# A change to a kernel

A Trainium2 kernel in raw Bass. Each change is traced through the code before it is run; then its result is given, and at the end why.

## The inputs

From the reference program:

~~~python
D_MODEL = 1024
BATCH = 1
SEQ = 1024
DEPTH = 1
HEAD_DIM = 64
N_Q_HEADS = 8
N_KV_HEADS = 2
Q_PER_KV = N_Q_HEADS // N_KV_HEADS
ATTN_WIDTH = N_Q_HEADS * HEAD_DIM
KV_WIDTH = N_KV_HEADS * HEAD_DIM
WINDOW = 128
BLOCK = 128
ROPE_THETA = 500000.0
ROT_DIM = HEAD_DIM // 4
POOL_WINDOWS = (2, 4, 8, 16)
N_POOL_GROUPS = len(POOL_WINDOWS)
POOL_WIDTH = D_MODEL - ATTN_WIDTH
POOL_GROUP_WIDTH = POOL_WIDTH // N_POOL_GROUPS
MIX_WIDTH = ATTN_WIDTH + POOL_WIDTH
IN_PROJ_WIDTH = ATTN_WIDTH + 2 * KV_WIDTH + POOL_WIDTH
D_FF = 2816
FFN_RESIDUAL_WEIGHT = 0.5
LN_EPS = 1e-5
DEEPNORM_ALPHA = (2.0 * DEPTH) ** 0.25
DEEPNORM_BETA = (8.0 * DEPTH) ** -0.25
N_SUBLAYERS = 3
ADA_WIDTH = 3 * N_SUBLAYERS * D_MODEL
NEG_INF = -1e30
kernel_name = "hymba_swa_sink_multiscale_pool_macaron_deepnorm_adaln"
_drawn_inputs = setup_inputs
def setup_inputs(seed: int = 0) -> dict:
    key = jax.random.key(seed)
    ks = jax.random.split(key, 24)
    L, D = DEPTH, D_MODEL
    def nrm(k, shape, scale):
        return jax.random.normal(k, shape, jnp.float32) * scale
    v_cols = jnp.ones((IN_PROJ_WIDTH,), jnp.float32).at[
        ATTN_WIDTH + KV_WIDTH:ATTN_WIDTH + 2 * KV_WIDTH].set(DEEPNORM_BETA)
    return {
        "x": nrm(ks[0], (BATCH, SEQ, D), 1.0),
        "c": nrm(ks[1], (BATCH, D), 1.0),
        "w_ada": nrm(ks[2], (L, D, ADA_WIDTH), 0.1 * D ** -0.5),
        "b_ada": nrm(ks[3], (L, ADA_WIDTH), 0.01),
        "ffn1_w1": nrm(ks[4], (L, D, D_FF), D ** -0.5),
        "ffn1_w3": nrm(ks[5], (L, D, D_FF), D ** -0.5),
        "ffn1_w2": nrm(ks[6], (L, D_FF, D), DEEPNORM_BETA * D_FF ** -0.5),
        "ln1_g": 1.0 + nrm(ks[7], (L, D), 0.05),
        "ln1_b": nrm(ks[8], (L, D), 0.05),
        "w_in": nrm(ks[9], (L, D, IN_PROJ_WIDTH), D ** -0.5) * v_cols,
        "b_in": nrm(ks[10], (L, IN_PROJ_WIDTH), 0.01),
        "attn_sinks": nrm(ks[11], (L, N_Q_HEADS), 0.5),
        "w_pool": nrm(ks[12], (L, N_POOL_GROUPS, POOL_GROUP_WIDTH, POOL_GROUP_WIDTH), POOL_GROUP_WIDTH ** -0.5),
        "pool_scale": 1.0 + nrm(ks[13], (L, POOL_WIDTH), 0.1),
        "w_out": nrm(ks[14], (L, MIX_WIDTH, D), DEEPNORM_BETA * MIX_WIDTH ** -0.5),
        "b_out": nrm(ks[15], (L, D), 0.01),
        "ln2_g": 1.0 + nrm(ks[16], (L, D), 0.05),
        "ln2_b": nrm(ks[17], (L, D), 0.05),
        "ffn2_w1": nrm(ks[18], (L, D, D_FF), D ** -0.5),
        "ffn2_w3": nrm(ks[19], (L, D, D_FF), D ** -0.5),
        "ffn2_w2": nrm(ks[20], (L, D_FF, D), DEEPNORM_BETA * D_FF ** -0.5),
        "ln3_g": 1.0 + nrm(ks[21], (L, D), 0.05),
        "ln3_b": nrm(ks[22], (L, D), 0.05),
    }
def setup_inputs(seed=0):
    import zlib
    import numpy as np
    out = dict(_drawn_inputs(seed))
    spreads = {}
    factors = {'b_ada': 8.0, 'b_in': 21.408, 'attn_sinks': 30.059, 'b_out': 7.036}
    for name, (base, spread) in spreads.items():
        noise = np.random.default_rng([zlib.crc32(name.encode()), seed]).standard_normal(out[name].shape)
        drawn = base * np.exp(spread * noise) if base else spread * noise
        out[name] = __import__('jax').numpy.asarray(drawn.astype(out[name].dtype))
    for name, factor in factors.items():
        out[name] = (out[name] * factor).astype(out[name].dtype)
    return out
~~~

## The kernel

This version passes the check below. Parts that the changes do not touch are left out, as marked.

~~~python
import concourse.bass as bass
from concourse import mybir
from contextlib import ExitStack
P = 128
D = 1024
S = 1024
H = 512
KC = D // P
FF = 2816
ITER = FF // (2 * P)
HEAD = 64
NH = 8
WIN = (2, 4, 8, 16)
PAD = 16
ALPHA = 2.0 ** 0.25
EPS = 1e-5
# ... lines 17 to 21 left out
MIX0 = 2 * ITER
ADA_EARLY = 2
ADA_UNITS = NVEC - ADA_EARLY
V_BADA, V_LN, V_BOUT, V_BIN, V_PS = 0, 72, 120, 128, 138
NV = 142
C_A, C_B, C_AG, C_AB, C_GATE, C_N = 0, 8, 16, 24, 32, 40
# ... lines 28 to 32 left out
NZ = 10
OUT0 = 2 * NZ
OUT_DMAS = 3
def pair_dmas(n):
    if n < MIX0 or n >= PAIR0[1]:
        return 2
    m = 2 * (n - MIX0)
    if m < OUT0:
        return sum(Z_DMAS[Z_ORDER[m // NZ][m % NZ + j][0]] for j in range(2))
# ... lines 42 to 47 stand in the diff
def layer(nc, t, o_out):
    f32, f32r, u32 = mybir.dt.float32, mybir.dt.float32r, mybir.dt.uint32
    ALU, ACT, AX = mybir.AluOpType, mybir.ActivationFunctionType, mybir.AxisListType
# ... lines 51 to 60 left out
    u_hi = at("u_hi", [P, KC, S], f32r)
    u_lo = at("u_lo", [P, KC, S], f32r)
    acc = at("acc", [P, KC, S], f32)
    w_raw = [at(f"w_raw{s}", [P, 2, KC, P], f32) for s in range(2)]
    w_hi = [at(f"w_hi{s}", [P, 2, KC, P], f32r) for s in range(2)]
    w_lo = [at(f"w_lo{s}", [P, 2, KC, P], f32r) for s in range(2)]
    hid = at("hid", [P, 4, PAD + H], f32)
    scratch = at("scratch", [P, 3, D], f32)
    ident = at("ident", [P, P], f32)
    ones = at("ones", [P, P], f32)
    mean_w = at("mean_w", [P, P], f32)
    vec = at("vec", [P, NV], f32)
    mods = at("mods", [P, NVEC * KC], f32)
    coef = at("coef", [P, 4 * C_N], f32)
# ... lines 75 to 77 left out
    var_eps = small[:, 4:8]
# ... lines 79 to 110 left out
    with ctx:
        ps = ctx.enter_context(nc.psum_tensor("ps", [P, 8, H], f32))
        def sem(name):
            return ctx.enter_context(nc.semaphore(name))
# ... lines 115 to 125 left out
        ab_done, silu_ok, g_ok, gh_ok, gl_ok = (sem(n) for n in ("ab_done", "silu_ok", "g_ok", "gh_ok", "gl_ok"))
        f_done, f_used = sem("f_done"), sem("f_used")
        ada_tile = [sem("ada_tile0"), sem("ada_tile1")]
        ada_acc, ada_red = sem("ada_acc"), sem("ada_red")
        ln_sum, ln_mean, ln_cent, ln_sq, sq_used = (sem(n) for n in ("ln_sum", "ln_mean", "ln_cent", "ln_sq", "sq_used"))
        ln_var, ln_veps, ln_rstd, ln_diag, ln_bc, ln_t = (sem(n) for n in ("ln_var", "ln_veps", "ln_rstd", "ln_diag", "ln_bc", "ln_t"))
        u32_ok, uh_ok, ul_ok, acc_ok = (sem(n) for n in ("u32_ok", "uh_ok", "ul_ok", "acc_ok"))
        z_done, z_used, o_used = sem("z_done"), sem("z_used"), sem("o_used")
        sink_in, tab_in, rope_in, mask_ok, sink_ok = sem("sink_in"), sem("tab_in"), sem("rope_in"), sem("mask_ok"), sem("sink_ok")
        shuf_ok, rope_s, rope_c, rope_ok = sem("shuf_ok"), sem("rope_s"), sem("rope_c"), sem("rope_ok")
        v_t, v_ok = sem("v_t"), sem("v_ok")
        pad_ok, win_ok, diff_ok, carry_ok = sem("pad_ok"), sem("win_ok"), sem("diff_ok"), sem("carry_ok")
        pool_done, ph_ok, pl_ok = sem("pool_done"), sem("ph_ok"), sem("pl_ok")
# ... lines 139 to 145 stand in the diff
        def new_input(st, c):
            if st == 0:
                return acc[:, c, tok(1)]
            return x_u32[:, c % 2] if st == 1 else scratch[:, 1 + c % 2, 0:H]
# ... lines 150 to 152 left out
        def load_ffn_pair(sp, f, i, j):
            for a, w in enumerate((w1[f], w3[f])):
                src = w.rearrange("(k p) n -> p k n", p=P)[:, :, bass.ds(i * (2 * P) + j * P, P)]
                sp.dma_start(w_raw[j][:, a], src).then_inc(raw_in[j], 16)
        def load_w2(sp, f, i):
            src = w2[f].rearrange("(m j p) n -> m p j n", p=P, j=2)[bass.ds(i, 1)]
            sp.dma_start(w2_raw[:, :, :], src.rearrange("m p j n -> (m p) j n")).then_inc(w2_in, 16)
        def load_mix_pair(sp, n):
            for j in range(2):
                m = 2 * (n - MIX0) + j
                dst = w_raw[n % 2][:, j]
                if m < OUT0:
                    kind, c = Z_ORDER[m // NZ][m % NZ]
                    src = t["w_in"].rearrange("(k p) n -> p k n", p=P)
# ... lines 167 to 173 left out
                else:
                    col = (m - OUT0) % KC * P
                    wo = t["w_out"][:, col:col + P]
                    for a in range(2):
                        src = wo[a * 4 * HEAD:(a + 1) * 4 * HEAD].rearrange("(c d) n -> d c n", d=HEAD)
# ... lines 179 to 183 left out
        def _(sp):
# ... lines 185 to 210 left out
            for n in range(MIX0 + 2, PAIR0[1]):
                sp.wait_ge(wl_ok, n - 1)
                load_mix_pair(sp, n)
            for j in range(2):
                sp.wait_ge(wl_ok, PAIR0[1] + j - 1)
                load_ffn_pair(sp, 1, 0, j)
            sp.wait_ge(yl_ok, 16)
            sp.wait_ge(pl_ok, 8)
            load_w2(sp, 1, 0)
            with sp.Fori(0, ITER - 1) as i:
# ... lines 221 to 227 stand in the diff
                sp.wait_ge(stored[s], 16 * (2 * KC // 4))
        @block.gpsimd
        def _(pool):
            pool.memset(ident[:, :], 0.0).then_inc(small_ok, 1)
            pool.memset(ones[:, :], 1.0).then_inc(small_ok, 1)
            pool.memset(mean_w[:, :], 1.0 / D).then_inc(small_ok, 1)
# ... lines 234 to 271 left out
        def split_product(pe, out, w_h, w_l, x_h, x_l, start, stop):
            pe.matmul(out, w_h, x_h, start=start, stop=False)
            pe.matmul(out, w_h, x_l, start=False, stop=False)
# ... lines 275 to 295 stand in the diff
                    pe.wait_ge(w2l_ok, 2 * (ITER * f + i) + 2)
                for d in range(d0, d1):
                    above(pe, f_used, 2 * KC * (ITER * f + i) + KC * h + d - 1)
                    out = ps[:, 4 + d % 2]
                    for j in range(2):
                        mm = split_product(pe, out, w2_hi[:, j, d * P:(d + 1) * P], w2_lo[:, j, d * P:(d + 1) * P],
                                           g_hi[:, h, j], g_lo[:, h, j], j == 0, j == 1)
                    mm.then_inc(f_done, 1)
            def ada_reduce(i):
                pe.wait_ge(ada_acc, KC * i + KC)
                for c in range(KC):
# ... lines 307 to 313 stand in the diff
                for b in range(4):
                    mm = pe.matmul(ps[:, 7, b:b + 1], scratch[:, 0, H + b * P:H + (b + 1) * P], mean_w[:, 0:1], start=True, stop=True)
                mm.then_inc(ln_var, 1)
            def spread(s):
                pe.wait_ge(ln_diag, s + 1)
                pe.matmul(ps[:, 7], ones[:, :], scratch[:, 1, 0:H], start=True, stop=True).then_inc(ln_bc, 1)
            pe.wait_ge(const_ok, 1)
            pe.wait_ge(c_in, 16)
            pe.transpose(ps[:, 3, 0:KC], c_rows[:, :], ident[0:KC, 0:KC]).then_inc(c_tr, 1)
# ... lines 323 to 325 left out
            def x_transpose(r):
                h, c = r // KC, r % KC
                above(pe, ul_ok, r - 3)
                for b in range(4):
                    mm = pe.transpose(ps[:, 4 + r % 4, b * P:(b + 1) * P], x_nat[:, 4 * h + b, c * P:(c + 1) * P], ident[:, :])
                mm.then_inc(x_tr, 1)
            for v in (1, 0):
                pe.wait_ge(early_acc[v], KC)
                for c in range(KC):
                    mm = pe.matmul(ps[:, 3, v * KC + c:v * KC + c + 1], acc[:, v, c * P:(c + 1) * P], ones[:, 0:1], start=True, stop=True)
            mm.then_inc(mod0_ps, 1)
# ... lines 337 to 340 left out
            def ffn(f):
                if f == 0:
                    def more_x(r0, r1):
# ... lines 344 to 350 stand in the diff
                    up(0, 0, 1, 1)
                    ada_reduce(0)
# ... lines 353 to 362 stand in the diff
                def steady(i, ada):
                    up(f, i, 0, 0)
                    up(f, i, 1, 0)
                    down(f, i - 1, 1)
                    up(f, i, 0, 1)
# ... lines 368 to 374 left out
                with pe.Fori(ADA_UNITS if f == 0 else 1, ITER - 1) as i:
                    steady(i, False)
                i, s = ITER - 1, 4 * f
# ... lines 378 to 403 stand in the diff
                    mm = pe.transpose(ps[:, 4 + 2 * h, b * P:(b + 1) * P], v_tr[:, b * P:(b + 1) * P], ident[:, :])
                mm.then_inc(v_t, 1)
            def scores(n):
# ... lines 407 to 411 left out
                for c in range(4):
                    out = ps[:, 2 + c // 2, c % 2 * 2 * P:(c % 2 + 1) * 2 * P]
                    k0, out = (0, out[:, P:]) if b == 0 else ((b - 1) * P, out)
                    mm = pe.matmul(out, q_sb[rows, c, q0:q0 + P], k_sb[rows, k0:(b + 1) * P], start=True, stop=True)
                mm.then_inc(sc_done, 1)
            def transposes(n):
                pe.wait_ge(prob_ok, n + 1)
                for c in range(4):
                    mm = pe.transpose(ps[:, 4, c * P:(c + 1) * P], probs[:, c], ident[:, :])
                mm.then_inc(t_done, 1)
            def values(n):
# ... lines 423 to 426 left out
                mm = pe.matmul(ps[:, 5], v_sb[:, b], pt[:, 0], start=True, stop=(b == 0))
                if b > 0:
                    mm = pe.matmul(ps[:, 5], v_sb[:, b - 1], pt[:, 1], start=False, stop=True)
                mm.then_inc(pv_done, 1)
            def pool_mix(r):
                pe.wait_ge(diff_ok, r + 1)
                pe.wait_ge(tab_in, 32)
# ... lines 434 to 456 stand in the diff
                    v_transposes(1)
                if 1 <= s <= 8:
# ... lines 459 to 471 left out
                if s >= 1:
                    values(7 + s)
# ... lines 474 to 498 stand in the diff
        @block.scalar
        def _(act):
            def w_split(n, slot, landed, used):
                if used is not None:
                    act.wait_ge(*used)
                act.wait_ge(raw_in[slot], landed)
                act.activation(w_hi[slot][:, :, :, :], w_raw[slot][:, :, :, :], ACT.Copy).then_inc(wh_ok, 1)
            def w2_split(f, i):
                above(act, f_done, 2 * KC * (ITER * f + i))
                act.wait_ge(w2_in, 16 * (ITER * f + i + 1))
                for j in range(2):
                    act.activation(w2_hi[:, j], w2_raw[:, j], ACT.Copy).then_inc(w2h_ok, 1)
            def silu(f, i, j, h):
                e = 4 * (ITER * f + i) + 2 * h + j
                act.wait_ge(ab_done, 2 * e + 1)
                act.activation(hid[:, j, 0:H], ps[:, 2 * j], ACT.Silu).then_inc(silu_ok, 1)
            def gate_hi(f, i, j, h):
                e = 4 * (ITER * f + i) + 2 * h + j
# ... lines 517 to 543 stand in the diff
                    (1, 4, t["b_in"][:, 512:IN_W], 6), (1, 10, t["pool_scale"], 4)]
            for r, row, src, n in rows:
                act.dma_start(vec_rows[r][row:row + n, :], src.rearrange("a (n p) -> (a n) p", p=P)).then_inc(vec_in, 16)
            for a in range(2):
                src = t["b_in"][:, a * 256:(a + 1) * 256].rearrange("a (c d) -> (a c) d", d=HEAD)
                act.dma_start(vec_rows[1][0:4, a * HEAD:(a + 1) * HEAD], src).then_inc(vec_in, 16)
# ... lines 550 to 553 left out
            def ffn(f):
                st, s = 4 * f, 4 * f - 1
                last = ITER - 1
                if f == 0:
# ... lines 558 to 560 left out
                    for c in range(KC):
                        input_hi(1, c)
                        if c == 3:
                            silu(0, 0, 0, 0)
# ... lines 565 to 579 stand in the diff
                        gate_hi(f, i, j, 1)
                        w_split(None, j, raw_count(PAIR0[f] + j) + 32 * (i + 1),
                                (ab_done, 8 * (ITER * f + i) + 6 + 2 * j))
# ... lines 583 to 589 left out
                with act.Fori(1, last) as i:
                    steady(i)
                for j in range(2):
# ... lines 593 to 603 stand in the diff
                    w_split(MIX0 + 1, 1, raw_count(MIX0 + 1), (ab_done, 8 * last + 8))
            ffn(0)
            def next_pair(m):
                n = MIX0 + m // 2 + 2
                w_split(n, n % 2, raw_count(n), (z_done, m + 1))
            def drain(m):
                h = m // NZ
                kind, c = Z_ORDER[h][m % NZ]
                act.wait_ge(z_done, m + 1)
# ... lines 613 to 644 left out
            def attn_hi(n):
                b, rows = n // 2, slice(n % 2 * HEAD, (n % 2 + 1) * HEAD)
                act.wait_ge(pv_done, n + 1)
                act.activation(u_hi[rows, 0:4, b * P:(b + 1) * P], ps[rows, 5].rearrange("p (c q) -> p c q", c=4), ACT.Copy).then_inc(yh_ok, 1)
            def pool_hi(r):
                h, g = r // 4, r % 4
                act.wait_ge(pool_done, r + 1)
                act.activation(u_hi[:, 4 + g, tok(h)], ps[:, 7], ACT.Copy, scale=vec[:, V_PS + g:V_PS + g + 1]).then_inc(ph_ok, 1)
            for c in range(KC):
                input_hi(2, c)
# ... lines 655 to 660 stand in the diff
            next_pair(3)
            v_store(0)
# ... lines 663 to 669 left out
                    drain(7)
                    next_pair(7)
# ... lines 672 to 677 stand in the diff
                    exps(s)
                drain(NZ + s)
# ... lines 680 to 697 left out
            squares(2)
            next_pair(OUT0 + KC + 1)
            next_pair(OUT0 + KC + 3)
            for c in range(KC):
# ... lines 702 to 714 stand in the diff
            def w_low(slot, n):
                dve.wait_ge(wh_ok, n + 1)
                dve.tensor_tensor(w_lo[slot][:, :, :, :], w_raw[slot][:, :, :, :], w_hi[slot][:, :, :, :].bitcast(f),
                                  ALU.subtract).then_inc(wl_ok, 1)
            def w2_low(f_, i):
                for j in range(2):
                    dve.wait_ge(w2h_ok, 2 * (ITER * f_ + i) + j + 1)
                    dve.tensor_tensor(w2_lo[:, j], w2_raw[:, j], w2_hi[:, j].bitcast(f), ALU.subtract).then_inc(w2l_ok, 1)
            def gated(f_, i, j, h):
                e = 4 * (ITER * f_ + i) + 2 * h + j
                dve.wait_ge(silu_ok, e + 1)
                dve.wait_ge(ab_done, 2 * e + 2)
                above(dve, gl_ok, e - 1)
# ... lines 728 to 734 stand in the diff
                    dve.wait_ge(f_done, q + 1)
# ... lines 736 to 741 stand in the diff
                    above(dve, ada_red, i)
                    dve.tensor_scalar(scratch[:, 2], scratch[:, k % 2], c_act[:, k:k + 1], None, ALU.mult).then_inc(ada_acc, 1)
                else:
                    dve.wait_ge(ada_acc, KC * i + k)
                    dve.scalar_tensor_tensor(scratch[:, 2], scratch[:, k % 2], c_act[:, k:k + 1], scratch[:, 2],
                                             ALU.mult, ALU.add).then_inc(ada_acc, 1)
# ... lines 748 to 756 left out
            def coefs(st):
                cf = C_N * st
# ... lines 759 to 768 left out
                if st == 1:
                    bias = vec[:, V_BOUT:V_BOUT + KC]
                    coef_op(dve.tensor_tensor, small[:, 56:64], gate, bias, ALU.mult)
                    coef_op(dve.tensor_tensor, ab, ab, small[:, 56:64], ALU.add)
                else:
                    coef_op(dve.tensor_scalar, gate, gate, 0.5, None, ALU.mult)
# ... lines 775 to 830 stand in the diff
                    dve.wait_ge(ada_in[v * KC + k], 16)
                    if k == 0:
                        dve.tensor_scalar(acc[:, v], ada_sb[v][:, k], c_act[:, k:k + 1], None, ALU.mult).then_inc(early_acc[v], 1)
                    else:
                        dve.wait_ge(early_acc[v], k)
                        dve.scalar_tensor_tensor(acc[:, v], ada_sb[v][:, k], c_act[:, k:k + 1], acc[:, v],
                                                 ALU.mult, ALU.add).then_inc(early_acc[v], 1)
            dve.wait_ge(vec_t, 2)
            dve.tensor_copy(vec[:, :], ps[:, 2, 0:NV]).then_inc(vec_ok, 1)
# ... lines 840 to 847 left out
            def ffn(f_):
                last = ITER - 1
                if f_ == 0:
# ... lines 851 to 868 left out
                    ada_store(0)
                    dve.wait_ge(mod_ok, 2)
# ... lines 871 to 885 stand in the diff
                    if ada:
                        for k in range(6, KC):
                            ada_step(i, k)
                    gated(f_, i, 1, 1)
# ... lines 890 to 917 left out
                with dve.Fori(ADA_UNITS if f_ == 0 else 1, last) as i:
                    steady(i, False)
                s = 4 * f_
                gated(f_, last, 0, 0)
# ... lines 922 to 958 stand in the diff
                dve.wait_ge(rope_in, 32 * (h + 1))
                tmp = hid[:, r % 2, 0:H]
                above(dve, rope_ok, r - 1)
# ... lines 962 to 965 left out
                dve.tensor_tensor(tmp, tmp, rope[:, 1], ALU.mult).then_inc(rope_s, 1)
                dve.tensor_tensor(x, x, rope[:, 0], ALU.mult).then_inc(rope_c, 1)
# ... lines 968 to 976 left out
            def windows(r):
# ... lines 978 to 981 left out
                n, src = 1, x
# ... lines 983 to 1011 left out
            def softmax(n):
                kv = n % 2
                own = ps[:, 2:4].rearrange("p b (c k) -> p (b c) k", c=2)[:, :, P:2 * P]
# ... lines 1015 to 1035 left out
            def masked_t(n):
                dve.wait_ge(t_done, n + 1)
                above(dve, pv_done, n)
                for a in range(2):
                    dve.tensor_tensor(pt[:, a], ps[:, 4].rearrange("p (c q) -> p c q", c=4),
                                      own_t[:, a].unsqueeze(1).broadcast_to([P, 4, P]), ALU.mult).then_inc(pt_ok, 1)
            def attn_low(n):
                b, rows = n // 2, slice(n % 2 * HEAD, (n % 2 + 1) * HEAD)
                dve.wait_ge(yh_ok, n + 1)
                dve.tensor_tensor(u_lo[rows, 0:4, b * P:(b + 1) * P], ps[rows, 5].rearrange("p (c q) -> p c q", c=4),
                                  u_hi[rows, 0:4, b * P:(b + 1) * P].bitcast(f), ALU.subtract).then_inc(yl_ok, 1)
# ... lines 1047 to 1054 stand in the diff
            dve.wait_ge(f_used, 2 * KC * ITER)
            total(1)
            dve.memset(pool_in[:, :, 0:PAD], 0.0).then_inc(pad_ok, 1)
# ... lines 1058 to 1095 left out
            for s in range(9):
# ... lines 1097 to 1105 left out
                if s < 7 and s % 2 == 0:
                    next_pair(OUT0 + 1 + s)
                if s >= 5:
                    pool_low(s - 1)
                    if s < 8:
# ... lines 1111 to 1120 stand in the diff
            deviation(2)
            diagonal(2)
            out_residual(OUT0 + KC + 3)
            next_pair(OUT0 + KC + 3)
            input_chunks(4, 0, 3)
            out_residual(OUT0 + KC + 4)
            input_chunks(4, 3, 6)
            out_residual(OUT0 + KC + 5)
            next_pair(OUT0 + KC + 5)
            input_chunks(4, 6, KC)
# ... lines 1131 to 1144 stand in the diff
    import numpy as np
    rot = HEAD // 4
# ... lines 1147 to 1171 left out
~~~

## The check

Each version is built for the chip and then run in the instruction-level simulator with its race detector on. The run must end, and the outputs must be finite and agree with the reference within bounds. A version can fail by a data race, a semaphore race, a deadlock, NaN or inf, wrong values, a read of memory that it has not written, or a refusal by the build. The simulator fills memory that was never written with NaN and refuses most reads of bytes that still belong to an earlier tile. The race detector takes semaphore waits and drains, with what follows from them, as order. Queue order serves between TensorE's matmuls and transposes, except in the row-tile case below; on another engine it does not order a compute instruction's write after an earlier compute instruction's read, whatever the distance. It also counts as data races, when nothing orders them, two engines on one PSUM bank and 32-partition quadrant, reads included; two matmuls from different row tiles of one tiling mode into one bank and quadrant; and two Pool instructions in which different Q7 cores both read or both write the same 16 partitions, the cores being counted from each operand's start partition. A wait on an engine's compute instruction covers its earlier compute instructions. Most reads of SBUF or PSUM bytes last written under another tensor's name are refused, padding included.

## Change 1, to the kernel above

~~~diff
--- before.py
+++ after.py
@@ -42,6 +42,8 @@
     return 2 * OUT_DMAS
 def raw_count(n):
     return 16 * sum(pair_dmas(x) for x in range(n % 2, n + 1, 2))
+def sum_count(s):
+    return (KC - 1) * (s + 1) if s < 1 else (KC - 1) * s + 1
 def above(eng, sem, n):
     if not isinstance(n, int) or n > 0:
         eng.wait_ge(sem, n)
@@ -139,7 +141,8 @@
         sc_done, prev_ok, sel_ok, max_ok, neg_ok, sd_ok = (sem(n) for n in ("sc_done", "prev_ok", "sel_ok", "max_ok", "neg_ok", "sd_ok"))
         exp_ok, den_ok, rec_ok, prob_ok = sem("exp_ok"), sem("den_ok"), sem("rec_ok"), sem("prob_ok")
         t_done, pt_ok, pv_done, yh_ok, yl_ok = (sem(n) for n in ("t_done", "pt_ok", "pv_done", "yh_ok", "yl_ok"))
-        fin_ok, fin_t, fin_sb = sem("fin_ok"), sem("fin_t"), sem("fin_sb")
+        fin_ok, fin_t = sem("fin_ok"), sem("fin_t")
+        fin_sb = [sem("fin_sb0"), sem("fin_sb1")]
         stored = [sem(f"stored{i}") for i in range(4)]
         def tok(h):
             return slice(h * H, (h + 1) * H)
@@ -221,7 +224,7 @@
                 prefetch(1, i)
             for r in range(2 * KC):
                 h, c = r // KC, r % KC
-                sp.wait_ge(fin_sb, r + 1)
+                sp.wait_ge(fin_sb[r % 2], r // 2 + 1)
                 dst = o_out[h * H:(h + 1) * H, c * P:(c + 1) * P].rearrange("(b p) n -> p b n", p=P)
                 sp.dma_start(dst, w_raw[0][:, r % 4 // 2, 4 * (r % 2):4 * (r % 2) + 4]).then_inc(stored[r % 4], 16)
             for s in range(4):
@@ -275,21 +278,34 @@
             return pe.matmul(out, w_l, x_h, start=False, stop=stop)
         @block.tensor
         def _(pe):
-            def chunk_product(out, slot, a, h, stage=None):
+            def chunk_product(out, slot, a, h, inside=None):
                 for k in range(KC):
-                    if stage is not None:
-                        pe.wait_ge(ul_ok, KC * stage + k + 1)
                     mm = split_product(pe, out, w_hi[slot][:, a, k], w_lo[slot][:, a, k],
                                        u_hi[:, k, tok(h)], u_lo[:, k, tok(h)], k == 0, k == KC - 1)
+                    if inside and k in inside:
+                        inside[k]()
                 return mm
-            def up(f, i, j, h, stage=None, between=None):
+            def staged_product(out, slot, h, stage, done, inside=None):
+                for k in range(KC):
+                    pe.wait_ge(ul_ok, KC * stage + k + 1)
+                    for a in range(2):
+                        mm = split_product(pe, ps[:, out + a], w_hi[slot][:, a, k], w_lo[slot][:, a, k],
+                                           u_hi[:, k, tok(h)], u_lo[:, k, tok(h)], k == 0, k == KC - 1)
+                        if k == KC - 1:
+                            mm.then_inc(done, 1)
+                    if inside and k in inside:
+                        inside[k]()
+            def up(f, i, j, h, stage=None, between=None, inside=None):
                 e = 4 * (ITER * f + i) + 2 * h + j
                 pe.wait_ge(wl_ok, PAIR0[f] + 2 * i + j + 1)
                 above(pe, g_ok, e - 1)
-                chunk_product(ps[:, 2 * j], j, 0, h, stage).then_inc(ab_done, 1)
+                if stage is not None:
+                    staged_product(2 * j, j, h, stage, ab_done, inside)
+                    return
+                chunk_product(ps[:, 2 * j], j, 0, h).then_inc(ab_done, 1)
                 if between:
                     between()
-                chunk_product(ps[:, 2 * j + 1], j, 1, h).then_inc(ab_done, 1)
+                chunk_product(ps[:, 2 * j + 1], j, 1, h, inside).then_inc(ab_done, 1)
             def down(f, i, h, d0=0, d1=KC):
                 if d0 == 0:
                     pe.wait_ge(gl_ok, 4 * (ITER * f + i) + 2 * h + 2)
@@ -307,7 +323,7 @@
                     mm = pe.matmul(ps[:, 6, c:c + 1], scratch[:, 2, c * P:(c + 1) * P], ones[:, 0:1], start=True, stop=True)
                 mm.then_inc(ada_red, 1)
             def mean(s):
-                pe.wait_ge(ln_sum, s + 1)
+                pe.wait_ge(ln_sum, sum_count(s))
                 pe.matmul(ps[:, 6], mean_w[:, :], scratch[:, 0, 0:H], start=True, stop=True).then_inc(ln_mean, 1)
             def variance(s):
                 pe.wait_ge(sq_used, KC * (s + 1))
@@ -344,7 +360,8 @@
                         pe.wait_ge(x_in1, 16)
                         for r in range(r0, r1):
                             x_transpose(r)
-                    up(0, 0, 0, 0, stage=0, between=lambda: more_x(KC, KC + 4))
+                    up(0, 0, 0, 0, stage=0)
+                    more_x(KC, KC + 4)
                     up(0, 0, 1, 0, between=lambda: more_x(KC + 4, KC + 6))
                     more_x(KC + 6, 2 * KC)
                     up(0, 0, 0, 1, stage=1)
@@ -353,10 +370,8 @@
                     down(0, 0, 0)
                 else:
                     pe.wait_ge(o_used, 2 * KC)
-                    up(1, 0, 0, 0, stage=4)
-                    mean(3)
-                    up(1, 0, 1, 0, between=lambda: variance(3))
-                    spread(3)
+                    up(1, 0, 0, 0, stage=4, inside={0: lambda: mean(3)})
+                    up(1, 0, 1, 0, between=lambda: variance(3), inside={4: lambda: spread(3)})
                     down(1, 0, 0)
                     up(1, 0, 0, 1, stage=5)
                     up(1, 0, 1, 1)
@@ -378,26 +393,41 @@
                 up(f, i, 0, 0)
                 up(f, i, 1, 0)
                 down(f, i - 1, 1)
-                up(f, i, 0, 1)
-                down(f, i, 0)
-                up(f, i, 1, 1, between=lambda: mean(s))
+                up(f, i, 0, 1, between=lambda: down(f, i, 0), inside={2: lambda: mean(s)})
+                up(f, i, 1, 1)
+                variance(s)
                 down(f, i, 1, 0, 2)
-                variance(s)
-                down(f, i, 1, 2, 5)
                 spread(s)
-                down(f, i, 1, 5, KC)
+                if f == 0:
+                    down(f, i, 1, 2, KC)
+                else:
+                    down(f, i, 1, 2, 5)
+                    pe.wait_ge(g_ok, 8 * ITER)
+                    for d in range(5, KC):
+                        down(f, i, 1, d, d + 1)
+                        finish(d - 5)
+            def finish(r):
+                h, c = r // KC, r % KC
+                pe.wait_ge(fin_ok, r + 1)
+                above(pe, fin_sb[r % 2], r // 2)
+                for b in range(4):
+                    mm = pe.transpose(ps[:, r % 2, b * P:(b + 1) * P], acc[:, c, h * H + b * P:h * H + (b + 1) * P], ident[:, :])
+                mm.then_inc(fin_t, 1)
             ffn(0)
-            def project(m, stage=None):
+            def project(m, stage=None, inside=None):
                 if m < 2:
                     pe.wait_ge(g_ok, 4 * ITER)
                 elif m - 2 < OUT0:
-                    pe.wait_ge(z_used, m - 1)
+                    pe.wait_ge(z_used, m - 1 + (stage is not None))
                 else:
                     pe.wait_ge(o_used, m - 1 - OUT0)
                 if m % 2 == 0:
                     pe.wait_ge(wl_ok, MIX0 + m // 2 + 1)
                 h = m // NZ if m < OUT0 else (m - OUT0) // KC
-                chunk_product(ps[:, m % 2], m // 2 % 2, m % 2, h, stage).then_inc(z_done, 1)
+                if stage is not None:
+                    staged_product(0, m // 2 % 2, h, stage, z_done)
+                else:
+                    chunk_product(ps[:, m % 2], m // 2 % 2, m % 2, h, inside).then_inc(z_done, 1)
             def v_transposes(h):
                 pe.wait_ge(z_used, NZ * h + 2)
                 for b in range(4):
@@ -434,23 +464,25 @@
                 above(pe, pl_ok, r)
                 pe.matmul(ps[:, 7], w_pool[:, r % 4], hid[:, 2 + r % 2, PAD:], start=True, stop=True).then_inc(pool_done, 1)
             project(0, stage=2)
-            project(1)
-            mean(1)
-            for m in range(2, 5):
-                project(m)
-                if m == 3:
-                    v_transposes(0)
+            project(2, inside={3: lambda: mean(1)})
+            project(3)
+            v_transposes(0)
+            project(4)
+            project(5)
             variance(1)
-            project(5)
+            project(6)
             spread(1)
-            for m in range(6, NZ):
+            for m in range(7, NZ):
                 project(m)
             for s in range(NZ):
                 if 1 <= s <= 8:
                     transposes(s - 1)
                 if s < 8:
                     scores(s)
-                project(NZ + s, stage=3 if s == 0 else None)
+                if s == 0:
+                    project(NZ, stage=3)
+                elif s > 1:
+                    project(NZ + s)
                 if s < 4:
                     pool_mix(s)
                 if s == 3:
@@ -474,25 +506,22 @@
             pe.wait_ge(yl_ok, 16)
             pe.wait_ge(pl_ok, 8)
             for m in range(KC):
-                project(OUT0 + KC + m)
-                if m == 0:
-                    mean(2)
+                project(OUT0 + KC + m, inside={0: lambda: mean(2)} if m == 0 else None)
                 if m == 2:
                     variance(2)
                 if m == 3:
                     spread(2)
             ffn(1)
-            def finish(r):
-                h, c = r // KC, r % KC
-                pe.wait_ge(fin_ok, r + 1)
-                above(pe, fin_sb, r - 1)
+            finish(3)
+            mean(5)
+            for r in range(4, KC):
+                finish(r)
+            for c in range(KC):
+                pe.wait_ge(ln_sq, KC * 5 + c + 1)
                 for b in range(4):
-                    mm = pe.transpose(ps[:, r % 2, b * P:(b + 1) * P], acc[:, c, h * H + b * P:h * H + (b + 1) * P], ident[:, :])
-                mm.then_inc(fin_t, 1)
-            for r in range(KC):
-                finish(r)
-            mean(5)
-            variance(5)
+                    mm = pe.matmul(ps[:, 2 + b, 0:1], scratch[:, 1 + c % 2, H + b * P:H + (b + 1) * P], mean_w[:, 0:1],
+                                   start=(c == 0), stop=(c == KC - 1))
+                mm.then_inc(sq_used, 1)
             spread(5)
             for r in range(KC, 2 * KC):
                 finish(r)
@@ -517,27 +546,41 @@
                 act.wait_ge(g_ok, e + 1)
                 above(act, f_done, 2 * KC * (ITER * f + i - 1) + KC * h + KC)
                 act.activation(g_hi[:, h, j], hid[:, 2 + j, 0:H], ACT.Copy).then_inc(gh_ok, 1)
-            def squares(s):
+            def squares(s, c0=0, c1=KC):
                 h = s % 2
-                for c in range(KC):
+                for c in range(c0, c1):
                     act.wait_ge(ln_cent, KC * s + c + 1)
                     if c >= 2:
                         act.wait_ge(sq_used, KC * s + c - 1)
                     act.activation(scratch[:, 1 + c % 2, H:], acc[:, c, tok(h)], ACT.Square).then_inc(ln_sq, 1)
             def input_hi(st, c):
                 h, n, cf = st % 2, KC * st + c, C_N * (st // 2)
-                act.wait_ge(u32_ok, n + 1)
                 if st < 2:
+                    act.wait_ge(u32_ok, n + 1)
                     act.activation(acc[:, c, tok(h)], ps[:, 4 + (KC * h + c) % 4], ACT.Copy, scale=ALPHA).then_inc(acc_ok, 1)
-                else:
+                    act.activation(u_hi[:, c, tok(h)], new_input(st, c), ACT.Copy).then_inc(uh_ok, 1)
+                    return
+                a, b = (coef[:, cf + x + c:cf + x + c + 1] for x in (C_A, C_B))
+                act.wait_ge(ln_t, n - 2 * KC + 1)
+                act.wait_ge(ul_ok, n - 1)
+                act.activation(new_input(st, c), acc[:, c, tok(h)], ACT.Identity, bias=b, scale=a).then_inc(u32_ok, 1)
+                act.activation(u_hi[:, c, tok(h)], acc[:, c, tok(h)], ACT.Identity, bias=b, scale=a).then_inc(uh_ok, 1)
+            def keep(st, c0=0, c1=KC):
+                h, cf = st % 2, C_N * (st // 2)
+                for c in range(c0, c1):
+                    act.wait_ge(uh_ok, KC * st + c + 1)
                     act.activation(acc[:, c, tok(h)], acc[:, c, tok(h)], ACT.Identity, bias=coef[:, cf + C_AB + c:cf + C_AB + c + 1],
                                    scale=coef[:, cf + C_AG + c:cf + C_AG + c + 1]).then_inc(acc_ok, 1)
-                act.activation(u_hi[:, c, tok(h)], new_input(st, c), ACT.Copy).then_inc(uh_ok, 1)
+            def affine(h, c):
+                s = 4 + h
+                g, b = (vec[:, V_LN + (4 + v) * KC + c:V_LN + (4 + v) * KC + c + 1] for v in range(2))
+                act.wait_ge(ln_t, KC * s + c + 1)
+                act.activation(acc[:, c, tok(h)], acc[:, c, tok(h)], ACT.Identity, bias=b, scale=g).then_inc(fin_ok, 1)
             def finish(r):
                 act.wait_ge(fin_t, r + 1)
                 above(act, stored[r % 4], 16 * (r // 4))
                 act.activation(w_raw[0][:, r % 4 // 2, 4 * (r % 2):4 * (r % 2) + 4], ps[:, r % 2].rearrange("p (b n) -> p b n", b=4),
-                               ACT.Copy).then_inc(fin_sb, 1)
+                               ACT.Copy).then_inc(fin_sb[r % 2], 1)
             act.dma_start(c_rows[:, :], t["c"].rearrange("a (n p) -> (a n) p", p=P)).then_inc(c_in, 16)
             rows = [(0, 0, t["b_ada"], 72), (0, 72, t["ln1_g"], 8), (0, 80, t["ln1_b"], 8), (0, 88, t["ln2_g"], 8),
                     (0, 96, t["ln2_b"], 8), (0, 104, t["ln3_g"], 8), (0, 112, t["ln3_b"], 8), (0, 120, t["b_out"], 8),
@@ -565,15 +608,17 @@
                             gate_hi(0, 0, 0, 0)
                     w2_split(0, 0)
                 else:
+                    squares(3, 0, 4)
                     silu(1, 0, 0, 0)
                     gate_hi(1, 0, 0, 0)
                     w2_split(1, 0)
-                    squares(3)
+                    squares(3, 4, KC)
                 silu(f, 0, 1, 0)
                 gate_hi(f, 0, 1, 0)
                 if f == 1:
                     for c in range(KC):
                         input_hi(5, c)
+                    keep(5)
                 def half1(i):
                     for j in range(2):
                         silu(f, i, j, 1)
@@ -593,11 +638,12 @@
                     silu(f, last, j, 0)
                     gate_hi(f, last, j, 0)
                 w2_split(f, last)
+                squares(4 * f, 0, 4)
                 silu(f, last, 0, 1)
                 gate_hi(f, last, 0, 1)
                 if f == 0:
                     w_split(MIX0, 0, raw_count(MIX0), (ab_done, 8 * last + 6))
-                squares(4 * f)
+                squares(4 * f, 4, KC)
                 silu(f, last, 1, 1)
                 gate_hi(f, last, 1, 1)
                 if f == 0:
@@ -655,6 +701,7 @@
             drain(0)
             drain(1)
             next_pair(1)
+            keep(2)
             squares(1)
             drain(2)
             drain(3)
@@ -672,6 +719,7 @@
             drain(8)
             drain(9)
             next_pair(9)
+            keep(3)
             for s in range(NZ):
                 if s < 8:
                     before_scores(s)
@@ -702,13 +750,25 @@
                 input_hi(4, c)
                 if c == 3:
                     next_pair(OUT0 + KC + 5)
+            keep(4)
             next_pair(OUT0 + KC + 7)
             ffn(1)
-            for r in range(KC):
-                finish(r)
-            squares(5)
-            for r in range(KC, 2 * KC):
-                finish(r)
+            for c in range(KC):
+                affine(0, c)
+                if c in (2, 4):
+                    finish(c - 2)
+            finish(4)
+            for c in range(KC):
+                act.wait_ge(ln_cent, KC * 5 + c + 1)
+                act.wait_ge(sq_used, KC * 5 + c - 1)
+                act.activation(scratch[:, 1 + c % 2, H:], acc[:, c, tok(1)], ACT.Square).then_inc(ln_sq, 1)
+                if c == 1:
+                    finish(6)
+            affine(1, 0)
+            for c in range(1, KC):
+                affine(1, c)
+                if c % 2 == 1:
+                    finish(KC + c - 1)
         @block.vector
         def _(dve):
             f = f32
@@ -728,7 +788,16 @@
                 dve.tensor_tensor(hid[:, 2 + j, 0:H], hid[:, j, 0:H], ps[:, 2 * j + 1], ALU.mult).then_inc(g_ok, 1)
                 dve.wait_ge(gh_ok, e + 1)
                 dve.tensor_tensor(g_lo[:, h, j], hid[:, 2 + j, 0:H], g_hi[:, h, j].bitcast(f), ALU.subtract).then_inc(gl_ok, 1)
-            def residual(f_, i, h, d0=0, d1=KC):
+            def add_total(s, d, used):
+                if d == 0:
+                    return
+                dve.wait_ge(*used)
+                own = sum_count(s - 1) if s else 0
+                first = scratch[:, 0, 0:H] if d > 1 else acc[:, 0, tok(s % 2)]
+                above(dve, ln_mean, s)
+                above(dve, ln_sum, own + d - 1)
+                dve.tensor_tensor(scratch[:, 0, 0:H], first, acc[:, d, tok(s % 2)], ALU.add).then_inc(ln_sum, 1)
+            def residual(f_, i, h, d0=0, d1=KC, s=None):
                 cf = C_N * (0 if f_ == 0 else 2) + C_GATE
                 for d in range(d0, d1):
                     q = 2 * KC * (ITER * f_ + i) + KC * h + d
@@ -736,6 +805,8 @@
                     above(dve, f_used, q + 1 - KC)
                     dve.scalar_tensor_tensor(acc[:, d, tok(h)], ps[:, 4 + d % 2], coef[:, cf + d:cf + d + 1], acc[:, d, tok(h)],
                                              ALU.mult, ALU.add).then_inc(f_used, 1)
+                    if s is not None:
+                        add_total(s, d, (f_used, q + 1))
             def ada_step(i, k):
                 dve.wait_ge(ada_tile[k % 2], 16 * (4 * i + k // 2 + 1))
                 if k == 0:
@@ -775,56 +846,62 @@
             def total(s):
                 h = s % 2
                 dve.tensor_reduce(scratch[:, 0, 0:H], acc[:, :, tok(h)].rearrange("p c n -> p n c"), AX.X, ALU.add).then_inc(ln_sum, 1)
-            def centre(s):
+            def add_square(s, c):
+                sq, sq_sum = scratch[:, 1 + c % 2, H:], scratch[:, 0, H:]
+                dve.wait_ge(ln_sq, KC * s + c + 1)
+                if c == 0:
+                    dve.tensor_copy(sq_sum, sq).then_inc(sq_used, 1)
+                else:
+                    dve.wait_ge(sq_used, KC * s + c)
+                    dve.tensor_tensor(sq_sum, sq_sum, sq, ALU.add).then_inc(sq_used, 1)
+            def centre(s, c0=0, c1=KC, sums=True):
                 h = s % 2
                 dve.wait_ge(ln_mean, s + 1)
-                sq_sum = scratch[:, 0, H:]
-                def add_square(c):
-                    dve.wait_ge(ln_sq, KC * s + c + 1)
-                    sq = scratch[:, 1 + c % 2, H:]
-                    if c == 0:
-                        dve.tensor_copy(sq_sum, sq).then_inc(sq_used, 1)
-                    else:
-                        dve.wait_ge(sq_used, KC * s + c)
-                        dve.tensor_tensor(sq_sum, sq_sum, sq, ALU.add).then_inc(sq_used, 1)
-                for c in range(KC):
+                for c in range(c0, c1):
                     dve.tensor_tensor(acc[:, c, tok(h)], acc[:, c, tok(h)], ps[:, 6], ALU.subtract).then_inc(ln_cent, 1)
-                    if c >= 2:
-                        add_square(c - 2)
-                add_square(KC - 2)
-                add_square(KC - 1)
+                    if c >= 2 and sums:
+                        add_square(s, c - 2)
+                if c1 == KC and sums:
+                    add_square(s, KC - 2)
+                    add_square(s, KC - 1)
             def deviation(s):
                 dve.wait_ge(ln_var, s + 1)
-                dve.tensor_scalar(var_eps, ps[:, 7, 0:4], EPS, None, ALU.add).then_inc(ln_veps, 1)
+                var = ps[:, 7, 0:4] if s < 5 else ps[:, 2:6, 0]
+                dve.tensor_scalar(var_eps, var, EPS, None, ALU.add).then_inc(ln_veps, 1)
             def diagonal(s):
                 dve.wait_ge(ln_rstd, s + 1)
                 dve.tensor_tensor(scratch[:, 1, 0:H].rearrange("p (b n) -> p b n", b=4),
                                   ident[:, :].unsqueeze(1).broadcast_to([P, 4, P]),
                                   rstd.unsqueeze(2).broadcast_to([P, 4, P]), ALU.mult).then_inc(ln_diag, 1)
-            def input_chunks(st, c0=0, c1=KC, tail=True):
+            def normal(s, c):
+                if c == 0:
+                    dve.wait_ge(ln_bc, s + 1)
+                src = acc[:, c, tok(s % 2)]
+                dve.tensor_tensor(src, src, ps[:, 7], ALU.mult).then_inc(ln_t, 1)
+            def input_chunks(st, c0=0, c1=KC):
                 h, cf = st % 2, C_N * (st // 2)
                 def low(c):
                     dve.wait_ge(uh_ok, KC * st + c + 1)
+                    dve.wait_ge(u32_ok, KC * st + c + 1)
                     dve.tensor_tensor(u_lo[:, c, tok(h)], new_input(st, c), u_hi[:, c, tok(h)].bitcast(f),
                                       ALU.subtract).then_inc(ul_ok, 1)
                 for c in range(c0, c1):
-                    a, b = (coef[:, cf + x + c:cf + x + c + 1] for x in (C_A, C_B))
                     if st < 2:
+                        a, b = (coef[:, cf + x + c:cf + x + c + 1] for x in (C_A, C_B))
                         dve.wait_ge(x_tr, KC * st + c + 1)
-                        src = ps[:, 4 + (KC * h + c) % 4]
+                        above(dve, ul_ok, KC * st + c - 1)
+                        dve.tensor_scalar(new_input(st, c), ps[:, 4 + (KC * h + c) % 4], a, b, ALU.mult, ALU.add).then_inc(u32_ok, 1)
                     else:
-                        s = st - 2
-                        if c == 0:
-                            dve.wait_ge(ln_bc, s + 1)
-                        src = acc[:, c, tok(h)]
-                        dve.tensor_tensor(src, src, ps[:, 7], ALU.mult).then_inc(ln_t, 1)
-                        dve.wait_ge(ln_t, KC * s + c + 1)
-                    above(dve, ul_ok, KC * st + c - 1)
-                    dve.tensor_scalar(new_input(st, c), src, a, b, ALU.mult, ALU.add).then_inc(u32_ok, 1)
+                        normal(st - 2, c)
                     if c >= 1:
                         low(c - 1)
                 if c1 == KC:
                     low(KC - 1)
+            def finish(r):
+                dve.wait_ge(fin_t, r + 1)
+                above(dve, stored[r % 4], 16 * (r // 4))
+                dve.tensor_copy(w_raw[0][:, r % 4 // 2, 4 * (r % 2):4 * (r % 2) + 4],
+                                ps[:, r % 2].rearrange("p (b n) -> p b n", b=4)).then_inc(fin_sb[r % 2], 1)
             dve.wait_ge(cact_ok, 1)
             for v in (1, 0):
                 for k in range(KC):
@@ -871,15 +948,21 @@
                     coef_op(dve.tensor_scalar, coef[:, C_GATE:C_GATE + KC], mods[:, 2 * KC:3 * KC], 1.0, None, ALU.add)
                     coef_op(dve.tensor_scalar, coef[:, C_GATE:C_GATE + KC], coef[:, C_GATE:C_GATE + KC], 0.5, None, ALU.mult)
                 else:
-                    total(3)
+                    centre(3, 0, 4)
                     gated(1, 0, 0, 0)
                     w2_low(1, 0)
-                    centre(3)
+                    centre(3, 4, KC)
                     deviation(3)
                     diagonal(3)
                     gated(1, 0, 1, 0)
-                    input_chunks(5)
-                    residual(1, 0, 0)
+                    input_chunks(5, 0, 2)
+                    dve.wait_ge(acc_ok, KC * 5)
+                    for c in range(KC):
+                        residual(1, 0, 0, c, c + 1)
+                        if c % 2 == 1 and c < 6:
+                            input_chunks(5, c // 2 + 2, c // 2 + 3)
+                    input_chunks(5, 5, KC)
+                    dve.wait_ge(acc_ok, KC * 6)
                 def half1(i, ada=False):
                     gated(f_, i, 0, 1)
                     w_low(0, PAIR0[f_] + 2 * i + 2)
@@ -922,37 +1005,32 @@
                 gated(f_, last, 1, 0)
                 residual(f_, last - 1, 1)
                 w2_low(f_, last)
+                residual(f_, last, 0, s=s)
+                centre(s, 0, 4)
                 gated(f_, last, 0, 1)
-                if f_ == 0:
-                    w_low(0, MIX0)
-                residual(f_, last, 0)
-                dve.wait_ge(f_used, 2 * KC * (ITER * f_ + last) + KC)
-                total(s)
-                centre(s)
+                centre(s, 4, KC)
                 gated(f_, last, 1, 1)
-                residual(f_, last, 1, 0, 2)
+                residual(f_, last, 1, 0, 1)
                 deviation(s)
                 diagonal(s)
-                residual(f_, last, 1, 2, 5)
                 if f_ == 0:
+                    residual(0, last, 1, 1, 4)
+                    w_low(0, MIX0)
+                    for c in range(4, KC):
+                        residual(0, last, 1, c, c + 1)
+                        input_chunks(2, c - 4, c - 3)
                     w_low(1, MIX0 + 1)
-                    input_chunks(2, 0, 3)
-                    residual(0, last, 1, 5, KC)
-                    input_chunks(2, 3, KC)
+                    input_chunks(2, 4, KC)
                 else:
-                    last_chunks(0, 0, 3)
-                    residual(1, last, 1, 5, KC)
-                    last_chunks(0, 3, KC)
-            def last_chunks(h, c0, c1):
-                s = 4 + h
-                for c in range(c0, c1):
-                    if c == 0:
-                        dve.wait_ge(ln_bc, s + 1)
-                    g, b = (vec[:, V_LN + (4 + v) * KC + c:V_LN + (4 + v) * KC + c + 1] for v in range(2))
-                    src = acc[:, c, tok(h)]
-                    dve.tensor_tensor(src, src, ps[:, 7], ALU.mult).then_inc(ln_t, 1)
-                    dve.wait_ge(ln_t, KC * s + c + 1)
-                    dve.tensor_scalar(src, src, g, b, ALU.mult, ALU.add).then_inc(fin_ok, 1)
+                    residual(1, last, 1, 1, 3, s=5)
+                    for c in range(3, KC):
+                        residual(1, last, 1, c, c + 1, s=5)
+                        normal(4, c - 3)
+                        if c == 6:
+                            finish(1)
+                    for c in range(KC - 3, KC):
+                        normal(4, c)
+                    finish(3)
             ffn(0)
             def rotate(r, x):
                 h = r // 5
@@ -1047,8 +1125,10 @@
             def out_residual(m):
                 d, h = (m - OUT0) % KC, (m - OUT0) // KC
                 dve.wait_ge(z_done, m + 1)
+                dve.wait_ge(acc_ok, KC * (3 + h))
                 dve.scalar_tensor_tensor(acc[:, d, tok(h)], ps[:, m % 2], coef[:, C_N + C_GATE + d:C_N + C_GATE + d + 1],
                                          acc[:, d, tok(h)], ALU.mult, ALU.add).then_inc(o_used, 1)
+                add_total(2 + h, d, (o_used, m - OUT0 + 1))
             def next_pair(m):
                 n = MIX0 + m // 2 + 2
                 w_low(n % 2, n)
@@ -1111,10 +1191,9 @@
                         windows(s)
                 if s >= 1:
                     attn_low(7 + s)
-            dve.wait_ge(o_used, KC)
-            total(2)
+            centre(2, 0, 4)
             out_residual(OUT0 + KC)
-            centre(2)
+            centre(2, 4, KC)
             out_residual(OUT0 + KC + 1)
             next_pair(OUT0 + KC + 1)
             out_residual(OUT0 + KC + 2)
@@ -1131,14 +1210,19 @@
             out_residual(OUT0 + KC + 6)
             out_residual(OUT0 + KC + 7)
             next_pair(OUT0 + KC + 7)
-            dve.wait_ge(o_used, 2 * KC)
             ffn(1)
-            dve.wait_ge(f_used, 4 * KC * ITER)
-            total(5)
-            centre(5)
+            centre(5, 0, 2, sums=False)
+            finish(5)
+            centre(5, 2, 4, sums=False)
+            finish(7)
+            centre(5, 4, KC, sums=False)
             deviation(5)
             diagonal(5)
-            last_chunks(1, 0, KC)
+            for c in range(KC):
+                normal(5, c)
+                if c >= 3 and c % 2 == 1:
+                    finish(KC + c - 2)
+            finish(2 * KC - 1)
 _PARAMS = ["w_ada", "b_ada", "ffn1_w1", "ffn1_w3", "ffn1_w2", "ln1_g", "ln1_b", "w_in", "b_in", "attn_sinks", "w_pool",
            "pool_scale", "w_out", "b_out", "ln2_g", "ln2_b", "ffn2_w1", "ffn2_w3", "ffn2_w2", "ln3_g", "ln3_b"]
 def _tables():
~~~

### Trace

Step 1. The diff, in order.
- `sum_count` is new and gives the `ln_sum` counts.
- `fin_sb` becomes two semaphores by parity of r; SP waits `fin_sb[r % 2]` at `r // 2 + 1`.
- `staged_product` interleaves two products in adjacent PSUM banks. `up` and `project` gain `inside`.
- `mean` waits `sum_count(s)`. In `ffn(0)`, `more_x` moves after the staged `up`. In `ffn(1)`, mean, variance and spread move inside products.
- The PE tail of `ffn` is reordered, and `finish(0..2)` moves among the last `down` calls, in banks 0 and 1.
- `project(0)` and `project(NZ)` become double; projections 1 and NZ+1 go.
- The PE end: `variance(5)` goes, and accumulating matmuls into banks 2 to 5 come in, incrementing `sq_used`.
- ACT: `squares` takes ranges, `input_hi` computes the affine itself, `keep` and `affine` are new, and finishes are of even r.
- DVE: `add_total`, split `centre`, `normal`, odd finishes, and `deviation` reading `ps[:, 2:6, 0]` at s=5.

Step 2. Does `sum_count` match the increments on `ln_sum`? It gives 7, 8, 15, 22, 29, 36 for s=0..5. Stage 0 adds 7, as `add_total` returns at d=0. Stage 1 keeps `total(1)`, one increment, making 8. Stages 2 to 5 add 7 each. In `add_total`, s=2 has own=8: d=1 waits 8, d=7 waits 14. The d=1 write to `scratch[:, 0, 0:H]` follows `above(dve, ln_mean, s)`, so the earlier mean has read it, and `used` covers the chunk just written. The counts agree.

Step 3. Is `staged_product` safe on banks 0 and 1? `project(0)` waits `g_ok` at `4 * ITER`. `project(NZ)` waits `z_used` at 10-1+1=10, so chunks 8 and 9 are both drained. The two k=7 products give z_done +1 each, a=0 first, in matmul completion order. The groups sit in different banks, so neither start flag clears the other's bits. `up` waits `g_ok` at e-1, which covers both banks of slot j after an earlier `up` of that slot; `up(1, 0, 0, 0, stage=4)` has `pe.wait_ge(o_used, 2 * KC)` before it. Sound.

Step 4. `input_hi` for st at least 2: does ACT overwrite `new_input` early? It waits `ul_ok` at n-1, which covers chunk c-2's `low`, and slots alternate by c%2. For c=0, n-1 covers chunk 6 of the previous stage, the same slot. `low` waits both `uh_ok` and `u32_ok`. The diagonal in `scratch[:, 1, 0:H]` was read by `spread`, and `ln_t` follows `ln_bc`. The order holds.

Step 5. `keep` against the residuals. `acc_ok` stands at 16 after stages 0 and 1, then 24, 32, 40, 48 after keep(2) to keep(5). `out_residual` waits `KC * (3 + h)` = 24 or 32; `ffn(1)` waits 40 before `residual(1, 0, 0)` and 48 after stage 5's chunks. `keep` itself waits `uh_ok`, so the reads of the normalized chunk are over. It fits.

Step 6. Stage 3 in split form: does ACT's `squares(3, 0, 4)` hang ahead of `silu`? DVE's `centre(3, 0, 4)` adds squares 0 and 1 at c=2 and c=3; ACT's c=2 needs `sq_used` 25 and c=3 needs 26. DVE subtracts chunk 2 before adding square 0, which ACT has already made. `mean(3)` is issued at k=0 of the staged product and does not depend on the later chunks. No cycle there.

Step 7. Finishes inside the last `down`. PE issues down 5, finish(0), down 6, finish(1), down 7, finish(2). finish(0) needs `fin_ok` 1: ACT `affine(0, 0)` after `normal(4, 0)`, which DVE runs after residual 3, and down 3 is already issued. DVE's `finish(1)` comes after residual 6 and needs `fin_t` 2, which needs down 6 and `fin_ok` 2, both available. finish(2) needs `fin_sb[0]` at 1, from ACT `finish(0)` at c=2. Banks 0 and 1 are free through `pe.wait_ge(g_ok, 8 * ITER)`. It advances.

Step 8. Parity of `fin_sb`. ACT runs 0, 2, 4, 6, 8, 10, 12, 14. DVE runs 1, 3, 5, 7, 9, 11, 13, 15. Each semaphore has one incrementing engine, and each `w_raw[0]` quarter is guarded by `stored[r % 4]`.

Step 9. The stage-5 squares. ACT waits `sq_used` at 39 for c=0, 40 for c=1, 41 for c=2. Stage 4 brings it to 40 by DVE; PE then adds one for each c after `ln_sq` 41 to 48. The DVE increments precede `ln_cent` 41 on the same engine, so the change of incrementing engine is ordered. Four groups are open in four separate banks, `ps[:, 2 + b, 0:1]`; the Trainium skill's PSUM page says a start flag clears bits over one bank only, so the sums survive. Banks 4 and 5 were drained by the last residuals before `centre(5)`.

Step 10. Who tells DVE that the sums are complete? `deviation(5)` still begins
`dve.wait_ge(ln_var, s + 1)`, so it waits for 6. The increment is in `variance`: `mm.then_inc(ln_var, 1)`. Its calls after the change:
- s=0 in the tail of `ffn(0)`: 1.
- s=1 after `project(5)`: 2.
- s=2 at m == 2: 3.
- s=3 as `between` of `up(1, 0, 1, 0)`: 4.
- s=4 in the tail of `ffn(1)`: 5.
The sixth call, `variance(5)`, is deleted. The loop put in its place ends with `mm.then_inc(sq_used, 1)`, and the next line is `spread(5)`. No new line increments `ln_var`. Could a hidden line supply it? The unchanged waits s+1 for s=0..5 fit one increment for each of the six earlier `variance` calls, and the final PE region is printed whole from `ffn(1)` through `spread(5)`. So `ln_var` stops at 5.

Step 11. What follows? DVE halts at `deviation(5)`. `var_eps` for s=5 is not written, `diagonal(5)` does not run, and `ln_diag` stays at 5. PE's `spread(5)` waits for 6. ACT, whose part making `rstd` is in left-out lines, and its `affine(1, 0)`, waiting `ln_t` 41, cannot go on either. SP stops at r=8 on `fin_sb[0]` 5. Every queue waits.

Step 12. Remaining places. `centre(5, ..., sums=False)` drops DVE's square sum, consistent with PE's. `ps[:, 2:6, 0]` is four elements per partition across banks 2 to 5, a legal single PSUM input, though not reached. The moved `more_x` still waits `ul_ok` through `x_transpose`. `v_transposes(0)` still waits `z_used` 2.

Step 13. Weighing. The counts, the buffer reuse and the bank use traced before stage 5 closed on explicit waits. The missing sixth `ln_var` increment is met on every schedule, late in the run, and stops the kernel before the second half of the output is stored. A race in the earlier reordering is possible but none was found. The forecast is a hang at `deviation(5)`.

Verdict before the run: it deadlocks (chance of passing: 4 in 100).

### Result

The version deadlocked.

~~~text
DeadlockException: Deadlock detected!
simulate(): machine quiescent with 18 timeline(s) still parked — deadlock:
  The program has branches, so an instruction said to be still to come may never run.
  Core 0: DVE is stuck at I-7775 (TensorScalarPtr, kernel.py:870): ln
~~~

## Trying a fix

Step 10 found it. Line 870, counted from the hunk header at 846, is the `tensor_scalar` in `deviation`. The cut `ln` fits its wait, `ln_var` at 6 against 5 increments. The final c=7 matmul can supply the sixth, since no printed wait needs its `sq_used` 48.

~~~diff
--- before.py
+++ after.py
@@ -522,5 +522,5 @@
                     mm = pe.matmul(ps[:, 2 + b, 0:1], scratch[:, 1 + c % 2, H + b * P:H + (b + 1) * P], mean_w[:, 0:1],
                                    start=(c == 0), stop=(c == KC - 1))
-                mm.then_inc(sq_used, 1)
+                mm.then_inc(sq_used if c < KC - 1 else ln_var, 1)
             spread(5)
             for r in range(KC, 2 * KC):
~~~

At c=7 the last matmul raises `ln_var` to 6, and a wait on it covers all earlier matmuls into banks 2 to 5. ACT's largest printed `sq_used` wait is 46, and the counter still reaches 47. Finishes 8 to 15 then advance in alternation. The risk is a race or a left-out wait in the final half, which the hang hid; the printed counts close, so passing is the likelier outcome. Chance of passing: 80 in 100.

The patched version passed the check.

The run confirms that the c=7 increment of `ln_var` ends the hang, and that a `sq_used` ending at 47 starves no wait, left-out lines included; the patched version was not run on a chip. The patch cures the fault: the read of `ps[:, 2:6, 0]` is ordered after the last matmul that writes it. It adds no wait and gives up no overlap and no part of the change. No second place to mend shows.

## Why change 1 failed

The rule comes from the code: a count that nothing raises is never reached. Before the change, `variance(5)` protected these lines: its last matmul raised the count for which `deviation(5)` waits. A chip would hang too; the Trainium skill's page on debugging hangs lists unsatisfiable semaphore waits as a cause.

The trace in hindsight. The forecast was right, and by the real cause. Step 10 decided it, and step 11 follows the stall correctly to `spread(5)`. Step 9's waits recount true: `KC * 5 + c - 1` is 39, 40, 41 for c = 0, 1, 2. Three side claims are false in whole or in part, and none bears on the verdict. Step 4 says that chunk 6 of the previous stage had the same slot; that holds from stage 3 on, but at stage 2 the previous stage's `new_input` is in `x_u32`, not in `scratch`. Step 1 says that variance moves inside a product in `ffn(1)`, but `up(1, 0, 1, 0, between=lambda: variance(3))` has it between two products before and after the change, and in the tail `variance(s)` follows a whole `up`. Step 11 gives ACT a part making `rstd` in left-out lines, but ACT's code after `ffn(1)`, with `affine` and `finish`, is printed whole and makes none. Steps 10 and 11 touch left-out lines: step 10 infers from the unchanged waits that no hidden line raises `ln_var`, and the lines that make `rstd` are not printed. The patched version's pass settles the doubts of steps 3 to 9 and 12 for the checker, the interleaved groups and the four-bank read among them.

To carry over. When a change replaces a block that raised a semaphore, list every wait on that semaphore and recount its increments up to the last stage, here six waits in `deviation` against five calls of `variance`.
